# A change to a kernel

A Trainium2 kernel in Tile. Each change is traced through the code before it is run; then its result is given, and at the end why.

## The inputs

From the reference program:

~~~python
D_MODEL = 2048
BATCH = 1
SEQ = 256
DEPTH = 2
N_MIXERS = 2
N_A = (DEPTH + 1) // 2
N_B = DEPTH // 2
S5_WIDTH = D_MODEL
S5_GROUP = 16
S5_GROUPS = S5_WIDTH // S5_GROUP
S5_STATE = 64
S5_DT_MIN = 1e-3
S5_DT_MAX = 1e-1
LRU_WIDTH = ((4 * D_MODEL // 3 + 255) // 256) * 256
LRU_BLOCKS = 16
LRU_BLOCK = LRU_WIDTH // LRU_BLOCKS
LRU_C = 8.0
CONV_WIDTH = 4
FFN_HIDDEN = ((8 * D_MODEL // 3 + 255) // 256) * 256
N_MOD = 6
EPS = 1e-6
kernel_name = "adaln_hybrid_s5_rglru_swiglu"
~~~

The reference program's inputs, by name, type and shape:

~~~text
x: float32 [1, 256, 2048]
c: float32 [1, 2048]
norm_g: float32 [2, 2, 2048]
w_ada: float32 [2, 2048, 12288]
b_ada: float32 [2, 12288]
s5_w_in: float32 [1, 2048, 2048]
s5_lam_re: float32 [1, 128, 64]
s5_lam_im: float32 [1, 128, 64]
s5_log_dt: float32 [1, 128]
s5_b_re: float32 [1, 128, 64, 16]
s5_b_im: float32 [1, 128, 64, 16]
s5_c_re: float32 [1, 128, 16, 64]
s5_c_im: float32 [1, 128, 16, 64]
s5_d: float32 [1, 2048]
s5_w_glu: float32 [1, 2048, 4096]
lru_w_in: float32 [1, 2048, 5632]
lru_conv_w: float32 [1, 4, 1, 2816]
lru_conv_b: float32 [1, 2816]
lru_w_rg: float32 [1, 16, 176, 176]
lru_b_rg: float32 [1, 2816]
lru_w_ig: float32 [1, 16, 176, 176]
lru_b_ig: float32 [1, 2816]
lru_lam: float32 [1, 2816]
lru_w_out: float32 [1, 2816, 2048]
ffn_w_gu: float32 [2, 2048, 11264]
ffn_w_down: float32 [2, 5632, 2048]
final_g: float32 [2048]
~~~

## The kernel

This version passes the check below. Parts that the changes do not touch are left out, as marked.

~~~python
import math
from contextlib import ExitStack
import numpy as np
import concourse.bass as bass
import concourse.tile as tile
from concourse import mybir
from concourse._compat import with_exitstack
from concourse.masks import make_identity
F32 = mybir.dt.float32
F32R = mybir.dt.float32r
I32 = mybir.dt.int32
AF = mybir.ActivationFunctionType
ALU = mybir.AluOpType
ADD, SUB, MUL = ALU.add, ALU.subtract, ALU.mult
PSUM = bass.MemoryType.PSUM
P = 128
T = 256
MAGIC = 12582912.0
LOG2E = 1.4426950408889634
LN2_HI = 0.693359375
LN2_LO = -2.12194440e-4
TWO_PI_A = 6.28125
TWO_PI_B = 0.0019350051879882812
TWO_PI_C = 2.0 * math.pi - TWO_PI_A - TWO_PI_B
PI_LIM = 3.1415925
def bc(ap, axis, n):
    ap = ap.unsqueeze(axis)
    shape = list(ap.shape)
    shape[axis] = n
    return ap.to_broadcast(shape)
# ... lines 31 to 54 left out
class S5:
    def __init__(self, nc, const, gen, ps, lam, bcd, ident):
        self.nc, self.const, self.gen, self.ps = nc, const, gen, ps
        self.lam, self.bcd, self.ident = lam, bcd, ident
        self.work = None
        self.gt = {}
        self.bct = {}
    def load(self):
        self.lam_t = self.const.tile([P, 4, 64], F32, name="s5lam")
        self.nc.sync.dma_start(self.lam_t, self.lam)
    def load_bc(self, t):
        if t < 16:
            bct = self.gen.tile([P, 4, 4, 16], F32, tag="bct", bufs=2, name=f"bct{t}")
            (self.nc.scalar if self.work else self.nc.sync).dma_start(bct, self.bcd[t])
            self.bct[t] = bct
    def prep(self, w):
        nc, c = self.nc, self.const
        v, s = nc.vector, nc.scalar
        N = 64
        lr, li, ldt = (self.lam_t[:, i] for i in range(3))
        self.dsk = self.lam_t[:, 3]
        self.ag = c.tile([P, 2, N, 4], F32, name="s5ag")
        self.al = c.tile([P, 3, N, 5], F32, name="s5al")
        self.dec = c.tile([P, N], F32, name="s5dec")
        self.ph = c.tile([P, 2, 2, N, 8], F32, name="s5ph")
        self.gs = c.tile([P, 2, 4, 4, 32], F32, name="s5gs")
        self.ls = [c.tile([P, 2, 4, 5, 32], F32, name=f"s5ls{i}") for i in range(4)]
        self.d0 = [c.tile([P, 4, 64], F32, name=f"s5d0{i}") for i in range(2)]
        self.T = [c.tile([P, 4, 4, 32], F32, name=f"s5T{i}") for i in range(3)]
        self.id4 = c.tile([P, 32], F32, name="s5id")
# ... lines 85 to 93 left out
        def one(nm):
            return w.tile([P, N], F32, tag=nm, name=nm)
        def two(nm):
            return w.tile([P, 2, N], F32, tag=nm, name=nm)
        mm = w.tile([P, 2, N, 4], F32, name="prm")
        nn = w.tile([P, 2, N, 4], F32, name="prn")
        ext = [mm.rearrange("p i n k -> p (i n k)")[:, N * i:N * i + N] for i in range(7)]
# ... lines 101 to 103 left out
            def wide(x):
                if not k:
                    return bc(x, 1, 2)
                return bc(x, 2, k)
# ... lines 108 to 116 left out
        def normalise(a):
            m = mm[:, :, :, 0]
            v.tensor_tensor(m, a, a, MUL)
            v.tensor_tensor(m[:, 0], m[:, 0], m[:, 1], ADD)
            v.tensor_scalar(m[:, 0], m[:, 0], -0.5, 1.5, MUL, ADD)
            v.tensor_tensor(a, a, bc(m[:, 0], 1, 2), MUL)
# ... lines 123 to 136 left out
        s.activation(hs, r, AF.Sin, scale=0.5)
# ... lines 138 to 169 left out
        for tau, pw in ((1, a1), (2, a2), (3, a3), (4, a4)):
# ... lines 171 to 201 left out
    def gen_gl(self, t):
# ... lines 203 to 208 left out
        B = [bct[:, i] for i in range(2)]
        C = [bct[:, 2 + i] for i in range(2)]
        m = [g.tile([P, 4, 5, 16], F32, tag=f"gm{i}", bufs=1, name=f"gm{i}_{t}") for i in range(2)]
        def prod(out, a, pw, n):
            e.tensor_tensor(out[:, :, 0:n], bc(a, 2, n), bc(pw, 3, 16), MUL)
        agr, agi = self.ag[:, 0, sl], self.ag[:, 1, sl]
        alr, ali, aln = (self.al[:, i, sl] for i in range(3))
        for ri in range(2):
# ... lines 217 to 219 left out
        for (x, pr, pi, dst, n, op1, pi2, op2) in (
                (C, alr, ali, self.ls[t % 4], 5, SUB, aln, SUB),
                (B, agr[:, :, 0:3], agi[:, :, 0:3], self.gs, 3, SUB, agi[:, :, 0:3], ADD)):
# ... lines 223 to 228 left out
    def gen_p(self, t):
# ... lines 230 to 233 left out
        pt = g.tile([P, 2, 4, 8, 8], F32, tag="pt", bufs=3, name=f"pt{t}")
# ... lines 235 to 237 left out
        for i in range(2):
            if self.work:
                pm = self.work.tile([P, 2, 4, 8, 8], F32, tag="sm", bufs=1, name=f"pm{i}_{t}")
            else:
                pm = g.tile([P, 2, 4, 128], F32, tag="G", bufs=2, name=f"pm{i}_{t}")
# ... lines 243 to 249 left out
    def gen2(self, t):
# ... lines 251 to 256 left out
        def tr(i):
            if i == 0:
                d["G"] = g.tile([P, 2, 4, 128], F32, tag="G", bufs=2, name=f"G{t}")
            pg = self.ps.tile([P, 4, 128], F32, tag="pg", bufs=1, name=f"pg{t}_{i}")
            for r in range(4):
                nc.tensor.transpose(pg[:, r], gs[:, i, r], self.ident)
            nc.scalar.activation(d["G"][:, i], pg, AF.Copy)
        def tt():
            d["tp"] = pt = self.ps.tile([P, 4, 32], F32, tag="pt", bufs=1, name=f"pt{t}")
            for i in range(2):
                for r in range(4):
                    nc.tensor.matmul(pt[32 * r:32 * r + 32], gs[:, i, r, 3], ls[:, i, r, 0:4], start=(i == 0),
                                     stop=(i == 1), tile_position=(0, 32 * r), skip_group_check=True)
            nc.vector.scalar_tensor_tensor(pt[:, 0], self.id4, self.dsk[:, 4 * t:4 * t + 1], pt[:, 0], MUL, ADD)
        def ev(q):
            for r in range(4):
                nc.scalar.activation(T4[32 * q:32 * q + 32, r, q:4], d["tp"][32 * r:32 * r + 32, 0:4 - q], AF.Copy)
        return [lambda: tr(0), tt, lambda: tr(1), lambda: [ev(q) for q in range(4)]]
    def u2(self, t, u):
        nc = self.nc
        U = self.work.tile([P, 4, 64], F32, tag="U2", bufs=3, name=f"U2_{t}")
        for r in range(4):
            for q in range(4):
                nc.scalar.activation(U[32 * q:32 * q + 32, r], u[32 * r:32 * r + 32, 64 * q:64 * q + 64], AF.Copy)
        self.gt[t]["U"] = U
    def states(self, t):
# ... lines 283 to 287 left out
        G, U = d["G"], d["U"]
        st = {}
        def mm(i, rr):
            if i == 0 and rr == 0:
                st["pv"] = self.ps.tile([P, 2, 4, 64], F32, tag="pv", bufs=1, name=f"pv{t}")
            for r in (rr, rr + 1):
                nc.tensor.matmul(st["pv"][:, i, r], G[:, i, r], U[:, r], start=True, stop=True)
        def chain():
# ... lines 296 to 298 left out
            def wt(nm):
                return w.tile([P, 2, T], F32, tag=nm, bufs=1, name=f"{nm}_{t}")
# ... lines 301 to 307 left out
            S = w.tile([P, 2, 4, 64], F32, tag="S", bufs=2, name=f"S_{t}")
# ... lines 309 to 315 left out
    def outs(self, t, done):
# ... lines 317 to 321 left out
        st = {}
        def out(r):
            U, S, T4 = d["U"], d["S"], d["T"]
            if r == 0:
                st["py"] = self.ps.tile([P, 4, 64], F32, tag="py", bufs=1, name=f"py{t}")
            py = st["py"]
            nc.tensor.matmul(py[:, r], T4[:, r], U[:, r], start=True, stop=False, skip_group_check=True)
            for j in range(2):
                nc.tensor.matmul(py[:, r, 1:64], ls[:, j, r, 1:5], S[:, j, r, 0:63],
                                 start=False, stop=(j == 1), skip_group_check=True)
        def fin(q):
            for r in range(4):
                done(t, r, q, st["py"][32 * q:32 * q + 32, r])
            if q == 3:
                del self.gt[t]
        return [lambda r=r: out(r) for r in range(4)] + [lambda: [fin(q) for q in range(4)]]
class Stream:
    def __init__(self, nc, raw, spl, items, nraw, npiece, cond, condz, ones, raw_mod):
        self.nc, self.raw, self.spl = nc, raw, spl
        self.items, self.nraw, self.npiece = items, nraw, npiece
# ... lines 342 to 344 left out
        self.tiles = {}
        self.pieces = []
        self.live = 0
        self.part = 0
        self.ps = self.ew = None
        self.bank = None
        self.rows = None
        self.late = False
        self.early = set()
        self.delay = False
        self.lazy = []
    def load(self, upto):
        while self.loaded < min(upto, len(self.items)):
            kind, ap, n = self.items[self.loaded]
            t = self.raw.tile([P, 2048], F32, tag="raw", name=f"raw{self.loaded}")
            nk = n if kind == "w" else 16
            self.nc.sync.dma_start(t[:, 0:nk * P], ap)
            self.tiles[self.loaded] = t
            self.loaded += 1
    def step(self):
        nc = self.nc
        i = self.done
        self.load(i + self.nraw)
        kind, _, n = self.items[i]
        t = self.tiles[i]
        if kind != "w":
            getattr(self, "ada_" + kind)(t, n)
# ... lines 372 to 377 left out
        wh = self.spl.tile([P, 8, P], F32R, tag="wh", name=f"wh{i}_{a}")
        wl = self.spl.tile([P, 8, P], F32R, tag="wl", name=f"wl{i}_{a}")
        src = t[:, a * P:b * P]
        dh = wh[:, 0:k].rearrange("p k m -> p (k m)")
        nc.scalar.activation(dh, src, AF.Copy)
# ... lines 383 to 393 left out
    def lows(self, n=100):
        while n and self.lazy:
            self.nc.vector.tensor_tensor(*self.lazy.pop(0), SUB)
            n -= 1
    def ada_a(self, t, n):
        self.nc.vector.tensor_tensor_reduce(t, t, self.cond, 1.0, 0.0, MUL, ADD, self.mod[:, n:n + 1])
    def ada_p(self, t, n):
        nc = self.nc
        q = n % 4
        if q == 0:
            self.bank = self.ps.tile([P, 512], F32, tag="pa", bufs=1, name=f"pa{n}")
# ... lines 405 to 409 left out
        if q == 3:
            rows = self.ew.tile([P, 512], F32, tag="par", bufs=1, name=f"par{n}")
            nc.scalar.activation(rows, self.bank, AF.Copy)
            self.rows = (rows, n)
    def cols(self, dst, src):
        if self.late:
            self.nc.vector.tensor_copy(dst, src)
        else:
            self.nc.scalar.activation(dst, src, AF.Copy)
    def rows_out(self):
        if self.rows:
            nc, (rows, n) = self.nc, self.rows
            pc = self.ps.tile([P, 4], F32, tag="pc", bufs=1, name=f"pc{n}")
            for j in range(4):
                nc.tensor.matmul(pc[:, j:j + 1], rows[:, j * P:j * P + P], self.ones[:, 0:1], start=True, stop=True)
            self.cols(self.mod[:, n - 3:n + 1], pc)
            self.rows = None
    def fill(self, n):
        for i in range(self.done, self.loaded):
            if n and self.items[i][0] == "q" and i not in self.early:
                self.ada_p(self.tiles[i], self.items[i][2])
                self.early.add(i)
                n -= 1
        self.skip()
    def skip(self):
        while self.done in self.early:
            self.done += 1
    def upto(self, n):
        while self.done < n:
            self.step()
    def ahead(self, n=1000):
        while n and self.done < len(self.items):
            kind = self.items[self.done][0]
            if kind == "q" or kind == "w" and self.live >= self.npiece:
                return
            self.step()
            n -= 1
    def next(self):
        if not self.pieces:
            self.ahead()
        self.cur = self.pieces.pop(0)
        return self.cur[0], self.cur[1]
    def used(self, wait=False):
        if self.cur[2]:
            self.live -= 1
            if not wait:
                self.ahead()
    def take(self, n):
        while len(self.pieces) < n:
            self.step()
        out, self.pieces = self.pieces[:n], self.pieces[n:]
        return out
    def free(self, n):
        self.live -= n
        self.ahead()
class Model:
    def __init__(self, ctx, tc, d, out):
        self.ctx, self.tc, self.nc, self.d, self.out = ctx, tc, tc.nc, d, out
        self.side = []
    def pump(self, n=1):
        while self.side and n:
            try:
                next(self.side[0])
                n -= 1
            except StopIteration:
                self.side.pop(0)
    def mac(self, bank, w, x, first, last):
        mm = self.nc.tensor.matmul
        wh, wl = w
        if first:
            mm(bank, wh, x, start=True, stop=False, skip_group_check=True)
            mm(bank[:, 0], wl, x[:, 0], start=False, stop=False, skip_group_check=True)
        else:
            mm(bank[:, 0], wl, x[:, 0], start=False, stop=False, skip_group_check=True)
            mm(bank, wh, x, start=False, stop=last, skip_group_check=True)
    def product(self, ps, rhs, nk, name, last=False):
        bank = self.bank(ps, name)
        for k in range(nk):
            self.mac(bank, self.st.next(), rhs(k), k == 0, k == nk - 1)
            if last and k > nk - 8:
                self.st.delay = True
            self.st.used(last == "hold" and k == nk - 1)
        return bank
    def product2(self, banks, rhs, nk=16, n=16, after={}, lead=0):
        w = [[], []]
        for k in range(nk + lead):
            if k < nk and k % n == 0:
                t = self.st.take(2 * n)
                w[0] += t[:n]
                w[1] += t[n:]
            for i, j in ((0, k), (1, k - lead)):
                if 0 <= j < nk:
                    self.mac(banks[i], w[i][j][0:2], rhs(j), j == 0, j == nk - 1)
                    if w[i][j][2]:
                        self.st.free(1)
            for f in after.get(k, ()):
                f()
    def bank(self, ps, name):
        return ps.tile([P, 2, T], F32, tag="mm", name=name)
    def halves(self, pool, bank, dst, name):
        nc = self.nc
        lo = pool.tile([P, T], F32, tag="evlo", bufs=2, name=f"lo_{name}")
        nc.scalar.activation(lo, bank[:, 1], AF.Copy)
        nc.vector.tensor_tensor(dst, bank[:, 0], lo, ADD)
    def split(self, dst, src):
        self.nc.scalar.activation(dst[:, 0], src, AF.Copy)
        self.nc.vector.tensor_tensor(dst[:, 1], src, dst[:, 0].bitcast(F32), SUB)
    def mods(self, layer, which):
        b = layer * 96 + which * 16
        m = self.mod[:, b:b + 16]
        self.nc.vector.tensor_tensor(m, self.modr[:, b:b + 16], self.bada[:, b:b + 16], ADD)
        return m
    def scale(self, layer, which):
        sc = self.mods(layer, 3 * which + 1)
        self.sh = self.mods(layer, 3 * which)
        self.gsc = self.gscs[:, layer, which]
        self.nc.vector.scalar_tensor_tensor(self.gsc, sc, 1.0, self.ng[:, 2 * layer + which], ADD, MUL)
    def sq_add(self, k, e=None):
        nc = self.nc
        e = e or nc.vector
        if k == 0:
            nc.scalar.activation(self.acc, self.X[:, k], AF.Square)
            return
        sq = self.sqp.tile([P, T], F32, tag="sq", bufs=2, name=f"sq{k}")
        nc.scalar.activation(sq, self.X[:, k], AF.Square)
        if k < 15:
            e.tensor_tensor(self.acc, self.acc, sq, ADD)
        self.sq = sq
    def norm_stat(self, ps, name):
        nc = self.nc
        var = self.sqp.tile([P, 2], F32, tag="var", bufs=1, name=f"var_{name}")
        rs = self.sqp.tile([P, 2], F32, tag="rs", bufs=1, name=f"rs_{name}")
        bank = self.bank(ps, f"nrm_{name}")
# ... lines 543 to 552 left out
        bank = self.bank(ps, f"nrb_{name}")
# ... lines 554 to 557 left out
    def norm_apply(self, name):
        nc, st = self.nc, self.st
        ts = {}
        def scaled(k):
            ts[k] = self.ew.tile([P, T], F32, tag="nt1", bufs=8, name=f"nt{name}_{k}")
            nc.scalar.activation(ts[k], self.X[:, k], AF.Copy, scale=self.gsc[:, k:k + 1])
# ... lines 564 to 568 left out
        rsb = self.ew.tile([P, T], F32, tag="rsb", bufs=1, name=f"rsb_{name}")
        def norm(k):
            if k >= 16:
                return
            if k in pool:
                nc.gpsimd.tensor_tensor(ts[k], ts[k], rsb, MUL)
            else:
                ts[k] = self.ew.tile([P, T], F32, tag="nt0", bufs=2, name=f"nt{name}_{k}")
                nc.vector.scalar_tensor_tensor(ts[k], self.X[:, k], self.gsc[:, k:k + 1], rs, MUL, MUL)
            nc.scalar.activation(self.H[:, k, 0], ts[k], AF.Identity, bias=self.sh[:, k:k + 1])
        def low(k):
            nc.vector.scalar_tensor_tensor(self.H[:, k, 1], ts[k], self.sh[:, k:k + 1],
                                           self.H[:, k, 0].bitcast(F32), ADD, SUB)
# ... lines 582 to 590 left out
    def modulate(self, ps, name):
        st = self.st
        stat = self.norm_stat(ps, name)
        next(stat)
        st.fill(1)
        n = len(st.lazy)
        st.ahead()
        st.lows(min(n, 1))
        next(stat)
        st.delay = False
        st.lows()
        st.fill(1)
        apply = self.norm_apply(name)
        next(apply)
        next(stat, None)
        st.fill(1)
        next(apply, None)
        banks = [self.bank(ps, f"{name}_first{i}") for i in range(2)]
        self.product2(banks, self.rhs_h)
        st.rows_out()
        return banks
    def rhs_h(self, k):
        return self.H[:, k]
    def ffn(self, layer, perm, nxt):
        nc, tc = self.nc, self.tc
        with ExitStack() as c:
            hp = c.enter_context(tc.tile_pool(name=f"ffn{layer}", bufs=1))
            ps = self.ps
            self.ew = hp
            first = self.modulate(ps, f"f{layer}")
            hid = hp.tile([P, 22, 2, T], F32R, name=f"hid{layer}")
            for half in range(2):
                for j in range(22):
                    nm = f"{layer}_{half}_{j}"
                    if j == 0 and half == 0:
                        bg, bu = first
                    else:
                        bg = self.product(ps, self.rhs_h, 16, f"g{nm}")
                        bu = self.product(ps, self.rhs_h, 16, f"u{nm}")
                    g = hp.tile([P, T], F32, tag="g", bufs=2, name=f"gs{nm}")
                    u = hp.tile([P, T], F32, tag="u", bufs=2, name=f"us{nm}")
                    self.halves(hp, bg, g, f"g{nm}")
                    nc.scalar.activation(g, g, AF.Silu)
                    self.halves(hp, bu, u, f"u{nm}")
                    nc.vector.tensor_tensor(u, g, u, MUL)
                    self.split(hid[:, j], u)
                    self.pump()
                if half == 0:
                    g2 = self.mods(layer, 5)
                elif nxt:
                    self.scale(*nxt)
                for m in range(16):
                    nm = f"{layer}_{half}_{m}"
                    if half == 1 and m == 15:
                        self.sq_add(14)
                    bd = self.product(ps, lambda k: hid[:, k], 22, f"d{nm}", half == 1 and m == 15)
                    if half == 1 and 0 < m < 15:
                        self.sq_add(m - 1)
                    x = self.X[:, m]
                    t = hp.tile([P, T], F32, tag="dt", bufs=2, name=f"dt{nm}")
                    gm = g2[:, m:m + 1]
                    nc.vector.scalar_tensor_tensor(t, bd[:, 1], gm, x, MUL, ADD)
                    if perm and half == 1:
                        nc.vector.scalar_tensor_tensor(
                            x.rearrange("p (m q) -> p q m", q=4), bd[:, 0].rearrange("p (q m) -> p q m", q=4), gm,
                            t.rearrange("p (q m) -> p q m", q=4), MUL, ADD)
                    else:
                        nc.vector.scalar_tensor_tensor(x, bd[:, 0], gm, t, MUL, ADD)
                    self.pump()
                if half == 1:
                    self.sq_add(15)
    def s5_layer(self):
        nc, tc, d = self.nc, self.tc, self.d
        st = self.st
        Y = self.X
        with ExitStack() as c:
            const = c.enter_context(tc.tile_pool(name="s5c", bufs=1))
            gen = c.enter_context(tc.tile_pool(name="s5g", bufs=1))
            s5ps = c.enter_context(tc.tile_pool(name="s5ps", bufs=1, space=PSUM))
            mm = c.enter_context(tc.tile_pool(name="s5mm", bufs=2, space=PSUM))
# ... lines 671 to 678 left out
            def ready(a, b):
                for m in (0, 16):
                    nc.vector.tensor_tensor(self.mod[:, m + a:m + b], self.modr[:, m + a:m + b],
                                            self.bada[:, m + a:m + b], ADD)
                self.sh, self.gsc = self.mod[:, 0:16], self.gscs[:, 0, 0]
                nc.vector.scalar_tensor_tensor(self.gsc[:, a:b], self.mod[:, 16 + a:16 + b], 1.0,
                                               self.ng[:, 0, a:b], ADD, MUL)
            def low(k):
                nc.vector.tensor_tensor(self.H[:, k, 1], nts[k % 8], self.H[:, k, 0].bitcast(F32), SUB)
            def norm(a, b):
                for k in range(a, b):
                    x, gsc, sh = self.X[:, k], self.gsc[:, k:k + 1], self.sh[:, k:k + 1]
                    nc.scalar.activation(self.H[:, k, 0], x, AF.Identity, bias=sh, scale=gsc)
                    (nc.gpsimd if k % 2 else nc.vector).tensor_scalar(nts[k % 8], x, gsc, sh, MUL, ADD)
                    if k > a:
                        low(k - 1)
                low(b - 1)
            stat = self.norm_stat(mm, "s5")
            with tc.tile_pool(name="s5prep", bufs=1) as pw:
# ... lines 698 to 714 left out
            s5.work = c.enter_context(tc.tile_pool(name="s5w", bufs=1))
            nts = [s5.work.tile([P, 2, T], F32, tag=nm, bufs=n, name=f"{nm}{i}_n")
# ... lines 717 to 732 left out
            def into(bank, k):
                wh, wl = st.next()
                h = self.H[:, k]
                nc.tensor.matmul(bank, wh, h[:, 0], start=(k == 0), stop=False)
                nc.tensor.matmul(bank, wh, h[:, 1], start=False, stop=False)
                nc.tensor.matmul(bank, wl, h[:, 0], start=False, stop=(k == 15))
            def in_bank(t):
                return mm.tile([P, 2, T], F32, tag="mm", name=f"in{t}")[:, 0]
# ... lines 741 to 769 left out
            def gelu(t, r, q, py):
                nc.scalar.activation(Y[32 * r:32 * r + 32, t, 64 * q:64 * q + 64], py, AF.Gelu_apprx_tanh)
            late = []
            cut = [0]
            def upto(n):
                for k in range(cut[0], n):
                    self.split(self.H[:, k], Y[:, k])
                cut[0] = max(n, cut[0])
# ... lines 778 to 804 left out
            def rhs(k):
                if k < 14:
                    upto(14)
                return self.H[:, k]
            out14, st15, out15 = s5.outs(14, gelu), s5.states(15), s5.outs(15, gelu)
            after = {3: st15, 5: out14 + [lambda: upto(15)], 13: out15 + [lambda: upto(16), st.rows_out]}
            banks = [mm.tile([P, 2, T], F32, tag="mm", name=f"glu{i}") for i in range(2)]
            self.product2(banks, rhs, after=after, lead=4)
            g1 = self.mods(0, 2)
            v, g = self.acc, s5.work.tile([P, 2, T], F32, tag="sm", bufs=1, name="gg0")
            lo = s5.work.tile([P, 2, T], F32, tag="sn", bufs=1, name="lo0")
# ... lines 816 to 820 left out
    def glu(self):
        nc, ps, d, g1 = self.nc, self.ps, self.d, self.mod[:, 32:48]
        with self.tc.tile_pool(name="glu", bufs=1) as wk:
            nc.scalar.dma_start(self.X, d["x"])
            V, G = {}, {}
            def gate(m):
                if m:
                    nc.scalar.activation(G[m], G[m], AF.Sigmoid)
            def add(m):
                if m:
                    nc.vector.scalar_tensor_tensor(V[m], V[m], g1[:, m:m + 1], G[m], MUL, MUL)
                nc.vector.tensor_tensor(self.X[:, m], self.X[:, m], V.pop(m), ADD)
            V[0] = self.acc
            for m in range(1, 15):
                bv = self.product(ps, self.rhs_h, 16, f"v{m}")
                if m > 1:
                    self.sq_add(m - 2)
                gate(m - 1)
                V[m] = wk.tile([P, T], F32, tag="v", bufs=2, name=f"vv{m}")
                self.halves(wk, bv, V[m], f"v{m}")
                bg = self.product(ps, self.rhs_h, 16, f"gt{m}")
                add(m - 1)
                G[m] = wk.tile([P, T], F32, tag="g", bufs=2, name=f"gg{m}")
                self.halves(wk, bg, G[m], f"gt{m}")
            bg = self.product(ps, self.rhs_h, 16, "gt15")
            self.sq_add(13)
            gate(14)
            g = wk.tile([P, T], F32, tag="g", bufs=2, name="gg15")
            self.halves(wk, bg, g, "gt15")
            add(14)
            nc.scalar.activation(g, g, AF.Sigmoid)
            nc.vector.tensor_scalar(g, g, g1[:, 15:16], None, MUL)
            self.scale(0, 1)
            bv = self.product(ps, self.rhs_h, 16, "v15", "hold")
            self.sq_add(14)
            v = wk.tile([P, T], F32, tag="v", bufs=2, name="vv15")
            self.halves(wk, bv, v, "v15")
            nc.vector.tensor_tensor(v, v, g, MUL)
            nc.vector.tensor_tensor(self.X[:, 15], self.X[:, 15], v, ADD)
            self.sq_add(15)
    def lru_prep(self, const, pw):
        nc, d, v = self.nc, self.d, self.nc.vector
        self.prm = prm = const.tile([P, 8, 22], F32, name="lrup")
        nc.sync.dma_start(prm, d["lruv"])
        self.nh = const.tile([P, 2, 22], F32, name="lrunh")
        self.hb = const.tile([P, 2, 22], F32, name="lruhb")
        yield
        v.tensor_scalar(self.hb, prm[:, 5:7], 0.5, None, MUL)
        lam = prm[:, 7]
        z, w, q, sm, a = (pw.tile([P, 22], F32, name=f"lp{i}") for i in range(5))
        v.tensor_scalar(z, lam, -1.0, None, MUL)
        v.tensor_tensor(a, lam, z, ALU.min)
        yield from exp_ops(nc, [pw.tile([P, 22], F32, name=f"lex{i}") for i in range(7)], w, a)
        v.tensor_scalar(q, w, 2.0, None, ADD)
        v.reciprocal(q, q)
        v.tensor_tensor(w, w, q, MUL)
        v.tensor_tensor(q, w, w, MUL)
        yield
        v.tensor_scalar(sm, q, 1.0 / 17, None, MUL)
        for i in range(15, 1, -2):
            v.scalar_tensor_tensor(sm, sm, 1.0 / i, q, ADD, MUL)
        yield
        v.tensor_scalar(sm, sm, 1.0, 2.0, ADD, MUL)
        v.tensor_tensor(sm, sm, w, MUL)
        v.scalar_tensor_tensor(sm, z, 0.0, sm, ALU.max, ADD)
        v.tensor_scalar(self.nh[:, 0], sm, -2.0, None, MUL)
        v.tensor_scalar(self.nh[:, 1], sm, -4.0, None, MUL)
    def lru_layer(self):
        nc, tc, d = self.nc, self.tc, self.d
        v, s, e = nc.vector, nc.scalar, nc.gpsimd
        with ExitStack() as c:
            big = c.enter_context(tc.tile_pool(name="lrub", bufs=1))
            ps = self.ps
            prm = self.prm
            xb = big.tile([P, 22, T], F32, name="xb")
            xr = [big.tile([P, T + 4], F32, name=f"xr{i}") for i in range(2)]
            for i in range(2):
                v.memset(xr[i][:, 0:4], 0.0)
            with tc.tile_pool(name="lrun", bufs=1) as nw:
                self.ew = nw
                first = self.modulate(ps, "lru")
            rps = c.enter_context(tc.tile_pool(name="lrurps", bufs=2, space=PSUM))
            wk = c.enter_context(tc.tile_pool(name="lruw", bufs=1))
            offs = [0]
            for j in range(22):
                offs.append(offs[-1] + len(lru_ks(j)))
            wri = {}
            def load_ri(j):
                if j < 22:
                    n = offs[j + 1] - offs[j]
                    wri[j] = wk.tile([P, 4, 2, P], F32, tag="wri", bufs=2, name=f"wri{j}")
                    nc.sync.dma_start(wri[j][:, 0:n], d["lruri"][:, offs[j]:offs[j + 1]])
            load_ri(0)
            load_ri(1)
            R = [dict() for _ in range(22)]
            G = [dict() for _ in range(22)]
            def wt(nm, j, bufs):
                return wk.tile([P, T], F32, tag=nm, bufs=bufs, name=f"{nm}{j}")
            def r0(j):
                ks = lru_ks(j)
                w = wri.pop(j)
                R[j]["ps"] = rps.tile([P, 2, T], F32, tag="ri", bufs=2, name=f"ri{j}")
                for i in range(2):
                    for a, k in enumerate(ks):
                        nc.tensor.matmul(R[j]["ps"][:, i], w[:, a, i], xb[:, k],
                                         start=(a == 0), stop=(a == len(ks) - 1))
                load_ri(j + 2)
            def r1(j):
                r = R[j]
                for nm in ("tr", "ti", "tau", "ex"):
                    r[nm] = wt(nm, j, 4 if nm != "tr" else 2)
                for i, nm in enumerate(("tr", "ti")):
                    s.activation(r[nm], r["ps"][:, i], AF.Tanh, bias=self.hb[:, i, j:j + 1], scale=0.5)
                for i, (nm, f) in enumerate((("tau", AF.Tanh), ("ex", AF.Exp))):
                    n = self.nh[:, i, j:j + 1]
                    s.activation(r[nm], r["tr"], f, bias=n, scale=n)
            def r2(j):
                r = R[j]
                r["a"] = wt("av", j, 4)
                tau, ex, a = r["tau"], r["ex"], r["a"]
                v.tensor_scalar(ex, ex, 0.5, 0.5, MUL, ADD)
                v.scalar_tensor_tensor(r["ti"], r["ti"], 1.0, xb[:, j], ADD, MUL)
                v.scalar_tensor_tensor(a, tau, -1.0, ex, ADD, MUL)
                v.scalar_tensor_tensor(ex, a, 2.0, ex, ADD, MUL)
                v.scalar_tensor_tensor(a, tau, 1.0, ex, ADD, MUL)
            def r3(j):
                if j % 2 == 0:
                    return
                for i in (j - 1, j):
                    s.activation(R[i]["tau"], R[i]["tau"], AF.Sqrt, scale=-1.0)
                for i in (j - 1, j):
                    r = R[i]
                    e.tensor_tensor(r["ti"], r["ti"], r["ex"], MUL)
                    e.tensor_tensor(r["tau"], r["tau"], r["ti"], MUL)
            def r4(j):
                if j % 2 == 0:
                    return
                for i in (j - 1, j):
                    v.tensor_tensor_scan(xb[:, i], R[i]["a"], R[i]["tau"], 0.0, MUL, ADD)
                    R[i].clear()
            def g0(j):
                G[j]["ps"] = self.product(ps, self.rhs_h, 16, f"lg{j}")
            def g1(j):
                G[j]["g"] = wt("gl", j, 3)
                self.halves(wk, G[j]["ps"], G[j]["g"], f"lg{j}")
            def g2(j):
                s.activation(G[j]["g"], G[j]["g"], AF.Gelu_apprx_tanh)
            def g3(j):
                v.tensor_tensor(xb[:, j], G[j]["g"], xb[:, j], MUL)
                G[j].clear()
                if j < 6:
                    self.split(dst[j], xb[:, j])
            ext = big.tile([P, 6, 2, T], F32R, name="yext")
            dst = [ext[:, k] for k in range(6)] + [self.H[:, k] for k in range(16)]
            def x0(j):
                if j < 2:
                    bank = first[j]
                else:
                    bank = self.product(ps, self.rhs_h, 16, f"xb{j}")
                x = xr[j % 2]
                self.halves(wk, bank, x[:, 4:], f"xb{j}")
                s.activation(xb[:, j], x[:, 4:], AF.Identity, bias=prm[:, 4, j:j + 1], scale=prm[:, 3, j:j + 1])
                for q in range(2, -1, -1):
                    v.scalar_tensor_tensor(xb[:, j], x[:, 1 + q:1 + q + T], prm[:, q, j:j + 1], xb[:, j], MUL, ADD)
            steps = ((x0, 0), (g0, 22), (r0, 4), (r4, 7), (r3, 6), (r2, 5), (r1, 4), (g3, 24), (g2, 23), (g1, 22))
            for it in range(46):
                for f, lag in steps:
                    if 0 <= it - lag < 22:
                        f(it - lag)
            ys = [6]
            def y(k):
                while ys[0] < min(k + 6, 22):
                    self.split(dst[ys[0]], xb[:, ys[0]])
                    ys[0] += 1
                return dst[k]
            wo = [self.bank(ps, f"wo{i}") for i in range(2)]
            self.product2(wo, y, 22, 11)
            g1v = self.mods(1, 2)
            for m in range(16):
                if m == 14:
                    self.scale(1, 1)
                if m == 15:
                    self.sq_add(14)
                bd = wo[m] if m < 2 else self.product(ps, lambda k: dst[k], 22, f"wo{m}", m == 15)
                if 0 < m < 15:
                    self.sq_add(m - 1)
                x = self.X[:, m]
                t = wk.tile([P, T], F32, tag="dt", bufs=2, name=f"dto{m}")
# ... lines 1009 to 1012 left out
    def run(self):
        nc, tc, ctx, d = self.nc, self.tc, self.ctx, self.d
        const = ctx.enter_context(tc.tile_pool(name="const", bufs=1))
        main = ctx.enter_context(tc.tile_pool(name="main", bufs=1))
        raw = ctx.enter_context(tc.tile_pool(name="raw", bufs=NRAW))
        spl = ctx.enter_context(tc.tile_pool(name="spl", bufs=NPIECE))
        self.ident = const.tile([P, P], F32, name="ident")
        make_identity(nc, self.ident)
        self.ones = const.tile([P, P], F32, name="ones")
        nc.vector.memset(self.ones, 1.0)
        self.mhalf = const.tile([P, 2], F32, name="mhalf")
        nc.vector.memset(self.mhalf, -0.5)
        condz = const.tile([P, 16, 32], F32, name="condz")
        nc.vector.memset(condz, 0.0)
        condt = const.tile([P, 16], F32, name="condt")
        nc.sync.dma_start(condt, d["ct"])
        nc.scalar.activation(condz[:, :, 0], condt, AF.Silu)
        self.bada = const.tile([P, 192], F32, name="bada")
        self.ng = const.tile([P, 5, 16], F32, name="ng")
        self.modr = const.tile([P, 192], F32, name="modr")
        self.mod = const.tile([P, 192], F32, name="mod")
        self.gscs = const.tile([P, 2, 2, 16], F32, name="gscs")
        self.acc = const.tile([P, T], F32, name="acc")
        self.sqp = const
        cond = main.tile([P, 2048], F32, name="cond")
        self.X = main.tile([P, 16, T], F32, name="X")
        self.H = main.tile([P, 16, 2, T], F32R, name="H")
        def ada(a, b):
            return [(KINDS[n], d["wada"][n], n) for n in range(a, b)]
        def mix(w, a, num, den=1, lead=0):
            o, a = [], list(a)
            acc = 0
            for i, x in enumerate(w):
                o.append(x)
                acc += num if i >= lead else 0
                while a and acc >= den:
                    o.append(a.pop(0))
                    acc -= den
            return o + a
        win = [("w", d["s5win"][m], 16) for m in range(16)]
        wglu = [("w", d["s5glu"][m], 16) for m in [*range(30), 31, 30]]
        gu = [[[("w", d[f"gu{l}"][h, m], 16) for m in range(44)] for h in range(2)] for l in range(2)]
        dn = [[[("w", d[f"dn{l}"][h, m], 11) for m in range(32)] for h in range(2)] for l in range(2)]
        lin = [("w", d["lruin"][m], 16) for m in range(44)]
        lout = [("w", d["lruout"][m], 11) for m in [0, 2, 1, 3] + list(range(4, 32))]
        early = ada(32, 60)
        ps, rest = ([x for x in early if x[0] == k] for k in "pa")
        pairs = [x for ab in zip(ps[4:], rest) for x in ab]
        items = [x for i in range(0, 16, 4) for x in ada(i, i + 4) + win[:i // 12] + ada(i + 16, i + 20)]
        items += win[1:3] + mix(win[3:], ps[0:4] + pairs, 28, 13)
        items += mix(wglu, ada(60, 80), 2, 3, 2) + gu[0][0][:2] + ada(80, 84) + mix(gu[0][0][2:], ada(84, 96), 1, 2)
        items += mix(dn[0][0], ada(96, 108), 3, 8) + mix(gu[0][1], ada(108, 134), 12, 20)
        items += mix(dn[0][1], ada(134, 140) + ada(144, 150), 3, 7)
        items += lin[:2] + ada(140, 144) + lin[2:22]
        items += mix(lin[22:], ada(150, 164), 2, 3) + mix(lout, ada(164, 176), 1, 2, 4)
        items += gu[1][0][:2] + ada(176, 180) + mix(gu[1][0][2:], ada(180, 192), 1, 2)
        items += dn[1][0] + gu[1][1] + dn[1][1]
        assert sorted(x[2] for x in items if x[0] != "w") == list(range(192))
        self.st = Stream(nc, raw, spl, items, NRAW, NPIECE, cond, condz, self.ones, self.modr)
        self.cond = cond
        self.st.ps = ctx.enter_context(tc.tile_pool(name="side", bufs=1, space=PSUM))
        self.st.ew = const
        self.s5_layer()
        self.ps = ctx.enter_context(tc.tile_pool(name="mm", bufs=4, space=PSUM))
        self.glu()
        with ExitStack() as c:
            lp = c.enter_context(tc.tile_pool(name="lrup", bufs=1))
            self.side.append(self.lru_prep(lp, lp))
            self.ffn(0, True, (1, 0))
            self.lru_layer()
        self.ffn(1, False, None)
        for _ in self.norm_stat(self.ps, "fin"):
            pass
# ... lines 1086 to 1089 left out
NRAW = 4
NPIECE = 4
KINDS = "p" * 32 + "ppppaaaappppaaaappppaaaapppp" + "a" * 20 + "qqqp" + "a" * 56 + "qqqp" + "a" * 32 + "qqqp" + "a" * 12
def lru_ks(j):
    b0, b1 = (128 * j) // 176, (128 * j + 127) // 176
    return list(range((176 * b0) // 128, (176 * (b1 + 1) - 1) // 128 + 1))
@with_exitstack
def trunk(ctx, tc, d, out):
    with tc.manual_schedule():
        Model(ctx, tc, d, out).run()
def lay_out(i):
    def blocks(w, nk):
        K, M = w.shape
        return w.reshape(K // (P * nk), nk, P, M // P, P).transpose(3, 0, 2, 1, 4).reshape(-1, P, nk * P)
    def pair(w, nk):
        b = blocks(w, nk)
        h = b.shape[0] // 2
        return np.stack([b[:h], b[h:]], 1).reshape(b.shape)
    def cols(a):
        a = a.reshape(a.shape[:-1] + (a.shape[-1] // P, P))
        return np.moveaxis(a, -1, 0)
# ... lines 1111 to 1126 left out
    def states(a):
        return a.reshape(64, 2, 64).transpose(1, 2, 0).reshape(P, 64)
    ldt = np.broadcast_to(i["s5_log_dt"][0][:, None], (P, 64))
    dsk = np.repeat(i["s5_d"][0].reshape(16, P).T, 4, axis=1)
    o["s5lam"] = np.stack([states(i["s5_lam_re"][0]), states(i["s5_lam_im"][0]), states(ldt), dsk], 1)
    def group(a):
        return a.reshape(16, 4, 2, 64, 16).transpose(0, 2, 3, 1, 4).reshape(16, P, 4, 16)
    o["s5bc"] = np.stack([group(i["s5_b_re"][0]), group(i["s5_b_im"][0]),
# ... lines 1135 to 1155 left out
def kernel(**inputs):
# ... lines 1157 to 1160 left out
    for name, a in lay_out({k: np.asarray(v) for k, v in inputs.items()}).items():
        arrays[f"in_{name}"] = a
        d[name] = nc.dram_tensor(f"in_{name}", a.shape, mybir.dt.from_np(a.dtype), kind="ExternalInput").ap()
    out = nc.dram_tensor("out_0_dram", (16, P, T), F32, kind="ExternalOutput").ap()
# ... lines 1165 to 1170 left out
~~~

## The check

Each version is built for the chip and then run in the instruction-level simulator with its race detector on. The run must end, and the outputs must be finite and agree with the reference within bounds. A version can fail by a data race, a semaphore race, a deadlock, NaN or inf, wrong values, a read of memory that it has not written, or a refusal by the build. The simulator fills memory that was never written with NaN and refuses most reads of bytes that still belong to an earlier tile. Tile gives a tile its slot at its first write; tiles of one tag take their slots in the order in which the code first writes them, while other ready work may be reordered; a deadlock over slots is found when the kernel is built.

## Change 1, to the kernel above

~~~diff
--- before.py
+++ after.py
@@ -353,11 +353,12 @@
         self.early = set()
         self.delay = False
         self.lazy = []
+        self.do = {"a": self.ada_a, "p": self.ada_p, "q": self.ada_p}
     def load(self, upto):
         while self.loaded < min(upto, len(self.items)):
             kind, ap, n = self.items[self.loaded]
             t = self.raw.tile([P, 2048], F32, tag="raw", name=f"raw{self.loaded}")
-            nk = n if kind == "w" else 16
+            nk = n if kind in "wr" else 16
             self.nc.sync.dma_start(t[:, 0:nk * P], ap)
             self.tiles[self.loaded] = t
             self.loaded += 1
@@ -368,7 +369,7 @@
         kind, _, n = self.items[i]
         t = self.tiles[i]
         if kind != "w":
-            getattr(self, "ada_" + kind)(t, n)
+            self.do[kind](t, n)
             self.done += 1
             self.skip()
             return
@@ -486,9 +487,9 @@
         bank = self.bank(ps, name)
         for k in range(nk):
             self.mac(bank, self.st.next(), rhs(k), k == 0, k == nk - 1)
-            if last and k > nk - 8:
+            if last in (True, "hold") and k > nk - 8:
                 self.st.delay = True
-            self.st.used(last == "hold" and k == nk - 1)
+            self.st.used(last in ("hold", "evict") and k == nk - 1)
         return bank
     def product2(self, banks, rhs, nk=16, n=16, after={}, lead=0):
         w = [[], []]
@@ -511,9 +512,9 @@
         lo = pool.tile([P, T], F32, tag="evlo", bufs=2, name=f"lo_{name}")
         nc.scalar.activation(lo, bank[:, 1], AF.Copy)
         nc.vector.tensor_tensor(dst, bank[:, 0], lo, ADD)
-    def split(self, dst, src):
+    def split(self, dst, src, e=None):
         self.nc.scalar.activation(dst[:, 0], src, AF.Copy)
-        self.nc.vector.tensor_tensor(dst[:, 1], src, dst[:, 0].bitcast(F32), SUB)
+        (e or self.nc.vector).tensor_tensor(dst[:, 1], src, dst[:, 0].bitcast(F32), SUB)
     def mods(self, layer, which):
         b = layer * 96 + which * 16
         m = self.mod[:, b:b + 16]
@@ -858,7 +859,7 @@
             nc.vector.tensor_tensor(v, v, g, MUL)
             nc.vector.tensor_tensor(self.X[:, 15], self.X[:, 15], v, ADD)
             self.sq_add(15)
-    def lru_prep(self, const, pw):
+    def lru_prep(self, const):
         nc, d, v = self.nc, self.d, self.nc.vector
         self.prm = prm = const.tile([P, 8, 22], F32, name="lrup")
         nc.sync.dma_start(prm, d["lruv"])
@@ -866,7 +867,7 @@
         self.hb = const.tile([P, 2, 22], F32, name="lruhb")
         yield
         v.tensor_scalar(self.hb, prm[:, 5:7], 0.5, None, MUL)
-        lam = prm[:, 7]
+        lam, pw = prm[:, 7], self.ew
         z, w, q, sm, a = (pw.tile([P, 22], F32, name=f"lp{i}") for i in range(5))
         v.tensor_scalar(z, lam, -1.0, None, MUL)
         v.tensor_tensor(a, lam, z, ALU.min)
@@ -896,39 +897,39 @@
             xr = [big.tile([P, T + 4], F32, name=f"xr{i}") for i in range(2)]
             for i in range(2):
                 v.memset(xr[i][:, 0:4], 0.0)
+            rip = c.enter_context(tc.tile_pool(name="lruri", bufs=2))
+            wri = []
+            def rw(t, n):
+                w = [rip.tile([P, 4, 2, P], F32R, tag=nm, name=f"{nm}{len(wri)}") for nm in ("wrh", "wrl")]
+                h, l = (x.rearrange("p a i m -> p (a i m)")[:, 0:n * P] for x in w)
+                s.activation(h, t[:, 0:n * P], AF.Copy)
+                v.tensor_tensor(l, t[:, 0:n * P], h.bitcast(F32), SUB)
+                wri.append(w)
+            self.st.do["r"] = rw
             with tc.tile_pool(name="lrun", bufs=1) as nw:
                 self.ew = nw
                 first = self.modulate(ps, "lru")
             rps = c.enter_context(tc.tile_pool(name="lrurps", bufs=2, space=PSUM))
             wk = c.enter_context(tc.tile_pool(name="lruw", bufs=1))
-            offs = [0]
-            for j in range(22):
-                offs.append(offs[-1] + len(lru_ks(j)))
-            wri = {}
-            def load_ri(j):
-                if j < 22:
-                    n = offs[j + 1] - offs[j]
-                    wri[j] = wk.tile([P, 4, 2, P], F32, tag="wri", bufs=2, name=f"wri{j}")
-                    nc.sync.dma_start(wri[j][:, 0:n], d["lruri"][:, offs[j]:offs[j + 1]])
-            load_ri(0)
-            load_ri(1)
             R = [dict() for _ in range(22)]
             G = [dict() for _ in range(22)]
             def wt(nm, j, bufs):
                 return wk.tile([P, T], F32, tag=nm, bufs=bufs, name=f"{nm}{j}")
             def r0(j):
                 ks = lru_ks(j)
-                w = wri.pop(j)
+                wh, wl = wri[j]
                 R[j]["ps"] = rps.tile([P, 2, T], F32, tag="ri", bufs=2, name=f"ri{j}")
                 for i in range(2):
                     for a, k in enumerate(ks):
-                        nc.tensor.matmul(R[j]["ps"][:, i], w[:, a, i], xb[:, k],
-                                         start=(a == 0), stop=(a == len(ks) - 1))
-                load_ri(j + 2)
+                        x = ext[:, k % 6]
+                        o, f, l = R[j]["ps"][:, i], a == 0, a == len(ks) - 1
+                        nc.tensor.matmul(o, wh[:, a, i], x[:, 0], start=f, stop=False)
+                        nc.tensor.matmul(o, wh[:, a, i], x[:, 1], start=False, stop=False)
+                        nc.tensor.matmul(o, wl[:, a, i], x[:, 0], start=False, stop=l)
             def r1(j):
                 r = R[j]
                 for nm in ("tr", "ti", "tau", "ex"):
-                    r[nm] = wt(nm, j, 4 if nm != "tr" else 2)
+                    r[nm] = wt(nm, j, 5 if nm != "tr" else 2)
                 for i, nm in enumerate(("tr", "ti")):
                     s.activation(r[nm], r["ps"][:, i], AF.Tanh, bias=self.hb[:, i, j:j + 1], scale=0.5)
                 for i, (nm, f) in enumerate((("tau", AF.Tanh), ("ex", AF.Exp))):
@@ -943,49 +944,68 @@
                 v.scalar_tensor_tensor(a, tau, -1.0, ex, ADD, MUL)
                 v.scalar_tensor_tensor(ex, a, 2.0, ex, ADD, MUL)
                 v.scalar_tensor_tensor(a, tau, 1.0, ex, ADD, MUL)
+            def group(j):
+                return range(j - j % 3, j + 1) if j % 3 == 2 or j == 21 else ()
             def r3(j):
-                if j % 2 == 0:
-                    return
-                for i in (j - 1, j):
+                for i in group(j):
                     s.activation(R[i]["tau"], R[i]["tau"], AF.Sqrt, scale=-1.0)
-                for i in (j - 1, j):
+                for i in group(j):
                     r = R[i]
                     e.tensor_tensor(r["ti"], r["ti"], r["ex"], MUL)
                     e.tensor_tensor(r["tau"], r["tau"], r["ti"], MUL)
             def r4(j):
-                if j % 2 == 0:
-                    return
-                for i in (j - 1, j):
+                for i in group(j):
                     v.tensor_tensor_scan(xb[:, i], R[i]["a"], R[i]["tau"], 0.0, MUL, ADD)
                     R[i].clear()
             def g0(j):
                 G[j]["ps"] = self.product(ps, self.rhs_h, 16, f"lg{j}")
+            spare = []
+            def room(j):
+                if j < 3:
+                    return (xr[0][:, 4:], xr[1][:, 4:], self.acc)[j]
+                if j % 4 == 3:
+                    tag = "wrh" if j < 11 else "wrl"
+                    spare.append(rip.tile([P, 4, T], F32, tag=tag, name=f"gl{j}"))
+                return spare[-1][:, (j - 3) % 4]
             def g1(j):
-                G[j]["g"] = wt("gl", j, 3)
+                G[j]["g"] = room(j)
                 self.halves(wk, G[j]["ps"], G[j]["g"], f"lg{j}")
             def g2(j):
                 s.activation(G[j]["g"], G[j]["g"], AF.Gelu_apprx_tanh)
             def g3(j):
                 v.tensor_tensor(xb[:, j], G[j]["g"], xb[:, j], MUL)
                 G[j].clear()
+            def g4(j):
                 if j < 6:
                     self.split(dst[j], xb[:, j])
             ext = big.tile([P, 6, 2, T], F32R, name="yext")
             dst = [ext[:, k] for k in range(6)] + [self.H[:, k] for k in range(16)]
             def x0(j):
-                if j < 2:
-                    bank = first[j]
-                else:
-                    bank = self.product(ps, self.rhs_h, 16, f"xb{j}")
+                if j > 1:
+                    first.append(self.product(ps, self.rhs_h, 16, f"xb{j}", "evict"))
+            def xe(j):
                 x = xr[j % 2]
-                self.halves(wk, bank, x[:, 4:], f"xb{j}")
-                s.activation(xb[:, j], x[:, 4:], AF.Identity, bias=prm[:, 4, j:j + 1], scale=prm[:, 3, j:j + 1])
+                self.halves(wk, first[j], x[:, 4:], f"xb{j}")
+                v.tensor_scalar(xb[:, j], x[:, 4:], prm[:, 3, j:j + 1], prm[:, 4, j:j + 1], MUL, ADD)
                 for q in range(2, -1, -1):
                     v.scalar_tensor_tensor(xb[:, j], x[:, 1 + q:1 + q + T], prm[:, q, j:j + 1], xb[:, j], MUL, ADD)
-            steps = ((x0, 0), (g0, 22), (r0, 4), (r4, 7), (r3, 6), (r2, 5), (r1, 4), (g3, 24), (g2, 23), (g1, 22))
-            for it in range(46):
+                self.st.ahead()
+            def x1(j):
+                self.split(ext[:, j % 6], xb[:, j], e)
+            gel = [0, 0]
+            def g23(it):
+                o, a = gel
+                b = max(a, min(a + 2, it - 22, 22)) if it > 28 else 0
+                for f, r in ((g4, (o, a)), (g2, (a, b)), (g3, (a, b))):
+                    for j in range(*r):
+                        f(j)
+                gel[:] = a, b
+            steps = ((r0, 4), (x0, 0), (x1, 1), (xe, 0), (g0, 22), (r4, 7), (r3, 6), (r2, 5), (r1, 4), (g23, 0), (g1, 22))
+            for it in range(47):
                 for f, lag in steps:
-                    if 0 <= it - lag < 22:
+                    if f == g23:
+                        g23(it)
+                    elif 0 <= it - lag < 22:
                         f(it - lag)
             ys = [6]
             def y(k):
@@ -1005,7 +1025,7 @@
                 if 0 < m < 15:
                     self.sq_add(m - 1)
                 x = self.X[:, m]
-                t = wk.tile([P, T], F32, tag="dt", bufs=2, name=f"dto{m}")
+                t = wt("tr", 100 + m, 2)
                 gm = g1v[:, m:m + 1]
                 v.scalar_tensor_tensor(t, bd[:, 1], gm, x, MUL, ADD)
                 v.scalar_tensor_tensor(x, bd[:, 0], gm, t, MUL, ADD)
@@ -1054,6 +1074,10 @@
         gu = [[[("w", d[f"gu{l}"][h, m], 16) for m in range(44)] for h in range(2)] for l in range(2)]
         dn = [[[("w", d[f"dn{l}"][h, m], 11) for m in range(32)] for h in range(2)] for l in range(2)]
         lin = [("w", d["lruin"][m], 16) for m in range(44)]
+        offs = np.cumsum([0] + [len(lru_ks(j)) for j in range(22)])
+        ri = [("r", d["lruri"][:, a:b].rearrange("p a i m -> p (a i m)"), 2 * int(b - a)) for a, b in zip(offs, offs[1:])]
+        lin[7:] = [x for i, w in enumerate(lin[7:]) for x in [*ri[i + 2:i + 3], w]]
+        lin[3:5] = [ri[0], lin[3], ri[1], lin[4]]
         lout = [("w", d["lruout"][m], 11) for m in [0, 2, 1, 3] + list(range(4, 32))]
         early = ada(32, 60)
         ps, rest = ([x for x in early if x[0] == k] for k in "pa")
@@ -1063,11 +1087,11 @@
         items += mix(wglu, ada(60, 80), 2, 3, 2) + gu[0][0][:2] + ada(80, 84) + mix(gu[0][0][2:], ada(84, 96), 1, 2)
         items += mix(dn[0][0], ada(96, 108), 3, 8) + mix(gu[0][1], ada(108, 134), 12, 20)
         items += mix(dn[0][1], ada(134, 140) + ada(144, 150), 3, 7)
-        items += lin[:2] + ada(140, 144) + lin[2:22]
-        items += mix(lin[22:], ada(150, 164), 2, 3) + mix(lout, ada(164, 176), 1, 2, 4)
+        items += lin[:2] + ada(140, 144) + lin[2:39]
+        items += mix(lin[39:], ada(150, 164), 2, 3, 7) + mix(lout, ada(164, 176), 1, 2, 4)
         items += gu[1][0][:2] + ada(176, 180) + mix(gu[1][0][2:], ada(180, 192), 1, 2)
         items += dn[1][0] + gu[1][1] + dn[1][1]
-        assert sorted(x[2] for x in items if x[0] != "w") == list(range(192))
+        assert sorted(x[2] for x in items if x[0] not in "wr") == list(range(192))
         self.st = Stream(nc, raw, spl, items, NRAW, NPIECE, cond, condz, self.ones, self.modr)
         self.cond = cond
         self.st.ps = ctx.enter_context(tc.tile_pool(name="side", bufs=1, space=PSUM))
@@ -1077,7 +1101,7 @@
         self.glu()
         with ExitStack() as c:
             lp = c.enter_context(tc.tile_pool(name="lrup", bufs=1))
-            self.side.append(self.lru_prep(lp, lp))
+            self.side.append(self.lru_prep(lp))
             self.ffn(0, True, (1, 0))
             self.lru_layer()
         self.ffn(1, False, None)
~~~

### Trace

1. Hunks in order.
- `Stream.__init__`: dispatch dict `self.do`. `load`: kind `"r"` moves `n*P` columns. `step`: uses the dict.
- `product`: `"evict"` skips the closing `ahead()`, and `delay` is limited to `True`/`"hold"`. `split`: optional engine.
- `lru_prep`: scratch comes from `self.ew`.
- `lru_layer`: pool `lruri` (tags `wrh`, `wrl`, 2 slots of 4096 B each). `r0` uses F32R splits and the `ext` ring of 6. `ti/tau/ex` get 5 slots. Groups of three replace pairs. `gl` moves to `xr`, `acc` and `lruri` slots. There are new `xe`, `x1`, `g4`, `g23`, and 47 trips. `dt` becomes `tr`.
- `run`: `"r"` items in `lin`, slice 39, `mix` lead 7, assert.

2. Does an `"r"` item reach `self.do[kind]` before `self.st.do["r"] = rw`? The order is lin0, lin1, ada(140..143), lin2, ri0, and so on. `KINDS` makes 140 a `"q"`, and `ahead` returns at `"q"`. Only `fill` in `modulate` passes it, and `rw` is set before `modulate("lru")`. Closed.

3. List arithmetic. `lin[7:]` becomes ri2, lin7, ri3, lin8 … ri21, lin26, lin27 … lin43. `lin[3:5]` becomes ri0, lin3, ri1, lin4. There are 66 items; ri_k sits at 9+2(k-2), so index 39 is ri17, followed by lin22. Thus `lin[:39]` holds lin0..21 as before. The assert skips `"wr"`, and the ada ranges are unchanged. The item's `n` is 2·len(ks), which matches the flattened `(a i m)` width and the `0:n*P` read in `rw`; every byte `r0` reads from `wh[:, a, i]` is written.

4. Can `rw(k)` ask for a slot before `r0(k-2)` is in the program? `ahead` steps `"r"` freely and stops at `"w"` when `live >= 4`. (The body of `step` is partly left out; `part` and the 8-block `wh` tiles show two pieces per 16-block item.) In `product2`, after k=7 lin2 is split and rw(0) follows; after k=15 lin3 and rw(1). Both slots are now used.
- Trips 2 and 3 split lin4 and lin5, with no `"r"` behind them.
- Trip 4: `r0(0)` comes first in `steps`, then `x0(4)` with `"evict"`, then `xe(4)`, whose `ahead()` finishes lin6 and steps rw(2). Its slot was last read by r0(0), already issued.
- Middle, trip j: `xe(j)` finishes lin(j+2) and steps rw(j-2); r0(j-4) opened the same trip.
- Trips 22 and 23: `g0` steps rw(20) and rw(21); r0(18) and r0(19) are already issued. r0(21) runs at trip 25.

Every wait points backwards in the code, so no slot cycle forms.

5. Is the `ext` ring filled in time and not overwritten early? From `lru_ks`, k lies within j-2..j+2. `x1(k)` runs at trip k+1, so x1(j+2) runs at j+3, before r0(j) at j+4. At trip j+4, x1(j+3) overwrites slot (j-3)%6 after r0(j); no later `r0` needs j-3. At j=21 the largest k is 2815//128 = 21. `xb[:, j]` is written by `xe(j)` one trip before `x1(j)` reads it, and the scan comes at j+7 or later. `g4` reuses `ext` from trip 30, after r0(21).

6. PSUM in `r0`: group i=0 ends with `stop=l` before i=1 starts in the same bank. The Trainium skill's PSUM page says a `first_mm` clears bits of the whole 2 KiB bank and not data, so the finished half keeps its values. The wh·hi, wh·lo and wl·hi products keep nearly full precision.

7. Slot counts with triples. r4 of group 0..2 runs at trip 9, ahead of r2 and r1. r1(0..4) fill five `tau` slots at trips 4..8; r1(5) at trip 9 follows r4. `av`: r2(0..3) at trips 5..8, r2(4) at trip 9 after r4, so 4 slots suffice. Last: `group(21)` is `range(21, 22)`, r3 at 27, r4 at 28. `tr` is read only inside r1.

8. `room`. g1(0) and g1(1) write `xr` at trips 22 and 23; the last `xe` is trip 21. `acc` is written at trip 24; its norm use is finished, and `sq_add(0)` rewrites it only in the wo loop. gl3 at trip 25 takes the slot of rw20, and gl7 at 29 that of rw21, both after their `r0`. gl11 and gl15 use `wrl`; gl19 at trip 41 needs readers 11..14 issued. `g23` gives b = 2, 4, 6, 8, 10, 12 at trips 29..34, then it-22; at trip 37 b = 15. So they are. Sizes agree: 4·256·4 = 4096 B.

9. Does `g23` run ahead of its data? b is at most it-22, so j is at most it-23, and g1(j) ran the trip before. All scans end at trip 28 and `it > 28` gates g3. Trip 44 reaches b = 22. `g4` covers 0..5 by trip 32, and `y` starts at `ys = [6]`. Complete.

10. Engines. `split` on `nc.gpsimd` has only SBUF operands, which is legal. `xe` uses `v.tensor_scalar` with two [P,1] F32 pointers of one dtype, legal. `first.append` keeps index j because `modulate` returns two banks and x0(2) adds the third. Bank tag `mm` has 4 slots and `xe` follows `x0` in the same trip.

11. `lru_prep`: `pw = self.ew` is taken at the second pump, inside `ffn(0)`, where `self.ew` is `hp`. With 76 pumps the generator can end there (the yields of `exp_ops` are left out); only `prm`, `nh` and `hb`, kept in `lp`, are read later.

12. Space in the LRU, bytes per partition, rounded to 32.
- const 7072 + sq 2048 + var, rs 64 + par 2048 = 11232.
- main 57344; raw 32768; spl 32768. Subtotal 134112.
- lp 704+192+192 = 1088; big 22528+2112+12288 = 36928; lruri 16384.
- wk: tr 2048, ti/tau/ex 15360, av 4096, evlo 2048 = 23552.

The total is 212064. The Trainium skill's SBUF page gives about 208 KiB usable, 212992. It fits by less than 1 KB, unless a left-out line of `norm_stat` or `ada_p` allocates more. Moving the scratch into `hp` saves 12·96 = 1152 B, just what makes it fit. The FFN phase reaches about 200864.

13. Forecast: no ordering, slot or index fault appears. The riskiest new access is the `wrh`/`wrl` write of `rw(k)`, closed by `r0` standing first in `steps` and `self.st.ahead()` standing at the end of `xe`. The remaining doubt is the narrow space margin. The version is expected to pass.

Verdict before the run: it passes the check (chance of passing: 80 in 100).

### Result

The version passed the check.

## Why change 1 passed

A near version deadlocked:

~~~text
DeadlockException: Deadlock detected!
Tile wri7_13597 (needed by I-13598, InstDMACopy from kernel.py::912) is waiting for a slot of tag 'wri' of pool 'lruw' (bufs=2); all of that tag's slots are held by wri5_13403, wri6_13505.
Tile tau4_13559 (needed by I-13563, InstActivation from kernel.py::948) is waiting for a slot of tag 'tau' of pool 'lruw' (bufs=4); all of that tag's slots are held by tau0_13187, tau1_13271, tau2_13367, tau3_13457.
If the tiles on a line above must be live at the same time, raise bufs= for their tag or give some of them another tag.
  line 1179, in kernel: with tile.TileContext(nc) as tc:
~~~

From that version to this one (the hunks that bear on the fault; 11 others are left out):

~~~diff
--- before.py
+++ after.py
@@ -897,4 +898,13 @@
             for i in range(2):
                 v.memset(xr[i][:, 0:4], 0.0)
+            rip = c.enter_context(tc.tile_pool(name="lruri", bufs=2))
+            wri = []
+            def rw(t, n):
+                w = [rip.tile([P, 4, 2, P], F32R, tag=nm, name=f"{nm}{len(wri)}") for nm in ("wrh", "wrl")]
+                h, l = (x.rearrange("p a i m -> p (a i m)")[:, 0:n * P] for x in w)
+                s.activation(h, t[:, 0:n * P], AF.Copy)
+                v.tensor_tensor(l, t[:, 0:n * P], h.bitcast(F32), SUB)
+                wri.append(w)
+            self.st.do["r"] = rw
             with tc.tile_pool(name="lrun", bufs=1) as nw:
                 self.ew = nw
@@ -902,24 +912,4 @@
             rps = c.enter_context(tc.tile_pool(name="lrurps", bufs=2, space=PSUM))
             wk = c.enter_context(tc.tile_pool(name="lruw", bufs=1))
-            offs = [0]
-            for j in range(22):
-                offs.append(offs[-1] + len(lru_ks(j)))
-            wri = {}
-            def load_ri(j):
-                if j < 22:
-                    n = offs[j + 1] - offs[j]
-                    wri[j] = wk.tile([P, 4, 2, P], F32R, tag="wri", bufs=2, name=f"wri{j}")
-                    nc.sync.dma_start(wri[j][:, 0:n].bitcast(F32), d["lruri"][:, offs[j]:offs[j + 1]])
-            def rw(j):
-                if True:
-                    w = wri[j][:, 0:len(lru_ks(j))]
-                    wh = wk.tile([P, 4, 2, P], F32R, tag="wrh", bufs=2, name=f"wrh{j}")
-                    h = wh[:, 0:len(lru_ks(j))]
-                    s.activation(h, w.bitcast(F32), AF.Copy)
-                    v.tensor_tensor(w, w.bitcast(F32), h.bitcast(F32), SUB)
-                    wrh[j] = wh
-            wrh = {}
-            load_ri(0)
-            load_ri(1)
             R = [dict() for _ in range(22)]
             G = [dict() for _ in range(22)]
@@ -937,9 +927,8 @@
                         nc.tensor.matmul(o, wh[:, a, i], x[:, 1], start=False, stop=False)
                         nc.tensor.matmul(o, wl[:, a, i], x[:, 0], start=False, stop=l)
-                load_ri(j + 2)
             def r1(j):
                 r = R[j]
                 for nm in ("tr", "ti", "tau", "ex"):
-                    r[nm] = wt(nm, j, 4 if nm != "tr" else 2)
+                    r[nm] = wt(nm, j, 5 if nm != "tr" else 2)
                 for i, nm in enumerate(("tr", "ti")):
                     s.activation(r[nm], r["ps"][:, i], AF.Tanh, bias=self.hb[:, i, j:j + 1], scale=0.5)
@@ -956,23 +945,29 @@
                 v.scalar_tensor_tensor(ex, a, 2.0, ex, ADD, MUL)
                 v.scalar_tensor_tensor(a, tau, 1.0, ex, ADD, MUL)
+            def group(j):
+                return range(j - j % 3, j + 1) if j % 3 == 2 or j == 21 else ()
             def r3(j):
-                if j % 2 == 0:
-                    return
-                for i in (j - 1, j):
+                for i in group(j):
                     s.activation(R[i]["tau"], R[i]["tau"], AF.Sqrt, scale=-1.0)
-                for i in (j - 1, j):
+                for i in group(j):
                     r = R[i]
                     e.tensor_tensor(r["ti"], r["ti"], r["ex"], MUL)
                     e.tensor_tensor(r["tau"], r["tau"], r["ti"], MUL)
             def r4(j):
-                if j % 2 == 0:
-                    return
-                for i in (j - 1, j):
+                for i in group(j):
                     v.tensor_tensor_scan(xb[:, i], R[i]["a"], R[i]["tau"], 0.0, MUL, ADD)
                     R[i].clear()
             def g0(j):
                 G[j]["ps"] = self.product(ps, self.rhs_h, 16, f"lg{j}")
+            spare = []
+            def room(j):
+                if j < 3:
+                    return (xr[0][:, 4:], xr[1][:, 4:], self.acc)[j]
+                if j % 4 == 3:
+                    tag = "wrh" if j < 11 else "wrl"
+                    spare.append(rip.tile([P, 4, T], F32, tag=tag, name=f"gl{j}"))
+                return spare[-1][:, (j - 3) % 4]
             def g1(j):
-                G[j]["g"] = wt("gl", j, 3)
+                G[j]["g"] = room(j)
                 self.halves(wk, G[j]["ps"], G[j]["g"], f"lg{j}")
             def g2(j):
@@ -986,19 +982,29 @@
             dst = [ext[:, k] for k in range(6)] + [self.H[:, k] for k in range(16)]
             def x0(j):
-                if j < 2:
-                    bank = first[j]
-                else:
-                    bank = self.product(ps, self.rhs_h, 16, f"xb{j}")
+                if j > 1:
+                    first.append(self.product(ps, self.rhs_h, 16, f"xb{j}", "evict"))
+            def xe(j):
                 x = xr[j % 2]
-                self.halves(wk, bank, x[:, 4:], f"xb{j}")
-                s.activation(xb[:, j], x[:, 4:], AF.Identity, bias=prm[:, 4, j:j + 1], scale=prm[:, 3, j:j + 1])
+                self.halves(wk, first[j], x[:, 4:], f"xb{j}")
+                v.tensor_scalar(xb[:, j], x[:, 4:], prm[:, 3, j:j + 1], prm[:, 4, j:j + 1], MUL, ADD)
                 for q in range(2, -1, -1):
                     v.scalar_tensor_tensor(xb[:, j], x[:, 1 + q:1 + q + T], prm[:, q, j:j + 1], xb[:, j], MUL, ADD)
+                self.st.ahead()
             def x1(j):
                 self.split(ext[:, j % 6], xb[:, j], e)
-            steps = ((r0, 4), (x0, 0), (g0, 22), (r1, 4), (x1, 0), (rw, 3), (r4, 7), (r3, 6), (r2, 5), (g3, 24), (g2, 23), (g1, 22))
-            for it in range(46):
+            gel = [0, 0]
+            def g23(it):
+                o, a = gel
+                b = max(a, min(a + 2, it - 22, 22)) if it > 28 else 0
+                for f, r in ((g4, (o, a)), (g2, (a, b)), (g3, (a, b))):
+                    for j in range(*r):
+                        f(j)
+                gel[:] = a, b
+            steps = ((r0, 4), (x0, 0), (x1, 1), (xe, 0), (g0, 22), (r4, 7), (r3, 6), (r2, 5), (r1, 4), (g23, 0), (g1, 22))
+            for it in range(47):
                 for f, lag in steps:
-                    if 0 <= it - lag < 22:
+                    if f == g23:
+                        g23(it)
+                    elif 0 <= it - lag < 22:
                         f(it - lag)
             ys = [6]
~~~

The tightest place is the `tau` slots of `r1`. `tau` of a tile is read last by the scan in `r4`, which here stands in the code before `r1` asks for that slot again. The order `(r4, 7), (r3, 6), (r2, 5), (r1, 4)` in `steps`, with `5 if nm != "tr"`, gives this. With groups of three, `r1(0)` to `r1(4)` fill five slots at trips 4 to 8. At trip 9 `r4(2)` frees three before `r1(5)`; at trip 11 tiles 3 to 7 hold five, and trip 12 frees 3 to 5.

The near version had four slots, pairs, and `(r1, 4)` before `(r4, 7)`. At trip 8 `r1(4)` asked for `tau4` while `r4(1)`, which frees `tau0` and `tau1`, came later in the same trip. The message says this: `tau4_13559` waits, held by tau0 to tau3. Likely the ring closes through `rw(5)`: its Scalar copy stands behind `r1(4)`, and its Vector subtraction stands ahead of `r4(1)`. The `wri7` line likely follows, since `r0(5)` needs `wrh[5]`.

The kernel before the change also had four slots and pairs, but its `r4` stood ahead of `r1`. The rule, a slot is free only after its last reader, comes from the message and from Tile's slot order. The build stops there, so no program reaches a chip.

The trace in hindsight. The forecast was right. Step 7 decided it: it ran `tau` through trips 4 to 9 and noted "r1(5) at trip 9 follows r4", the order that the near version lacked. Step 4 closed the other slot risk: `r0` stands first and `self.st.ahead()` ends `xe`, so rw(2) at trip 4 comes after `r0(0)`.



The total of step 12 recounts to 212064 bytes, less than 1 KB under the about 208 KiB usable. The pass settles its open doubt that left-out lines of `norm_stat` or `ada_p` might overflow the space at build. Step 4 inferred two pieces per item from a partly left-out `step`, and step 11 rested on the left-out yields of `exp_ops`; the run is consistent with both. Behaviour on a chip is not run.

To carry over. When a change regroups or reorders the stages of a software pipeline, list for each tag the trip of the last reader and of the next first write, and check that within a shared trip the reader's stage stands first in the step order and that the slots cover the largest group in flight.
